# A change to a kernel

A Trainium2 kernel in raw Bass. Each change is traced through the code before it is run; then its result is given, and at the end why.

## The inputs

From the reference program:

~~~python
D_MODEL = 1024
BATCH = 1
SEQ = 256
DEPTH = 2
GRID_W = 64
NA_HEADS = 8
NA_HEAD_DIM = 64
NA_WIDTH = NA_HEADS * NA_HEAD_DIM
NA_WIN_ROWS = 8
NA_WIN_COLS = 16
NA_COL_BLOCK = NA_WIN_COLS
NA_KEY_COL_BLOCK = 2 * NA_WIN_COLS
DIFF_HEADS = 4
DIFF_HEAD_DIM = 64
DIFF_QK_WIDTH = DIFF_HEADS * 2 * DIFF_HEAD_DIM
DIFF_V_WIDTH = DIFF_HEADS * 2 * DIFF_HEAD_DIM
MLA_HEADS = 8
MLA_NOPE_DIM = 64
MLA_ROPE_DIM = 32
MLA_V_DIM = 64
MLA_Q_RANK = 384
MLA_KV_RANK = 256
MLA_WIDTH = MLA_HEADS * MLA_V_DIM
N_BRANCH = 3
BRANCH_WIDTH = 512
D_IN = 3 * NA_WIDTH + 2 * DIFF_QK_WIDTH + DIFF_V_WIDTH + MLA_Q_RANK + MLA_KV_RANK + MLA_ROPE_DIM + N_BRANCH * D_MODEL
D_FF = -(-8 * D_MODEL // (3 * 256)) * 256
ROPE_THETA = 500000.0
DIFF_ROT_DIM = DIFF_HEAD_DIM // 4
Q_BLOCK = 128
DN_ALPHA = (2 * DEPTH) ** 0.25
DN_BETA = (8 * DEPTH) ** -0.25
LN_EPS = 1e-5
RMS_EPS = 1e-6
CHUNK = 128
N_HEADS = 8
N_KV_HEADS = 2
HEAD_DIM = 64
GQA_GROUP = N_HEADS // N_KV_HEADS
SG_HEADS = 8
CONV_W = 3
def setup_inputs(seed=0):
    out = dict(first_inputs(seed))
    for name, value in second_inputs(seed + 1).items():
        if name != "x":
            out[name + "_2"] = value
    return out
def setup_inputs(seed=0):
    import zlib
    import numpy as np
    out = dict(_drawn_inputs(seed))
    spreads = {}
    factors = {'b_gate': 8.0,
     'na_rpb': 8.0,
     'diff_subln_g': 8.0,
     'mla_q_norm_g': 8.0,
     'mla_kv_norm_g': 8.0,
     'w_mla_qb': 3.157,
     'k_norm_g_2': 2.686,
     'sg_norm_g_2': 3.865,
     'conv_b_2': 3.826}
    for name, (base, spread) in spreads.items():
        noise = np.random.default_rng([zlib.crc32(name.encode()), seed]).standard_normal(out[name].shape)
        drawn = base * np.exp(spread * noise) if base else spread * noise
        out[name] = __import__('jax').numpy.asarray(drawn.astype(out[name].dtype))
    for name, factor in factors.items():
        out[name] = (out[name] * factor).astype(out[name].dtype)
    return out
~~~

## The kernel

This version passes the check below. Parts that the changes do not touch are left out, as marked.

~~~python
from contextlib import ExitStack
from collections import defaultdict, namedtuple
from itertools import chain
import math
import concourse.bass as bass
from concourse import mybir
F32 = mybir.dt.float32
F32R = mybir.dt.float32r
BF16 = mybir.dt.bfloat16
ALU = mybir.AluOpType
ACT = mybir.ActivationFunctionType
AX = mybir.AxisListType
P = 128
S = 256
D = 1024
DEPTH = 2
RING = 3
SPLIT = 4
PIECE = 2048
FF = 2816
FC = 256
NSTEP = FF // FC
NA_W, DIFF_W = 1536, 1536
MLA_Q, MLA_KV, MLA_R = 384, 256, 32
MLA_COL = NA_W + DIFF_W
PROJ = MLA_COL + MLA_Q + MLA_KV + MLA_R
# ... lines 27 to 30 left out
C = NA_W
# ... lines 32 to 67 left out
    def up(self, name, n=1):
        self[name] += n
        return self[name]
def ffn_names(b, L):
    seq = [((b, L, "up", 0), (PIECE, PIECE))]
# ... lines 73 to 75 left out
def gemm_names():
    seq = []
    for L in range(DEPTH):
        seq += [((1, L, "n", j), (PIECE, PIECE)) for j in range(3)]
        seq += [((1, L, "d", j), (PIECE, PIECE)) for j in range(2)]
# ... lines 81 to 89 stand in the diff
        seq += [((1, L, "b", 2, j), (PIECE,)) for j in range(2)]
        seq += [((1, L, "w", j), (PIECE, PIECE)) for j in range(2)]
        seq += ffn_names(1, L)
    for L in range(DEPTH):
# ... lines 94 to 97 left out
def spread(ap, shape, axis=1):
    return ap.unsqueeze(axis).broadcast_to(shape)
def build(nc, t, out):
    first, after, call, size = {}, {}, {}, []
    for name, pieces in gemm_names():
        first[name], after[name], call[name] = len(size), len(size) + len(pieces), len(call) + 1
# ... lines 104 to 106 left out
        ps = ctx.enter_context(nc.psum_tensor("ps", [P, 8, 512], F32))
# ... lines 108 to 120 left out
def sync_program(k):
    SP, t, m, s = k.nc.sync, k.t, k.m, k.s
    n = Count()
    def load_piece(src, kts, width, src2=None):
# ... lines 125 to 152 left out
        kt = 0
        for kts in sizes:
# ... lines 155 to 160 left out
    def out_of_psum(name):
        for th in range(2):
            bank, nth = k.bank[name, th]
            SP.wait_ge(k.free[bank], nth)
# ... lines 165 to 167 left out
    for L in range(DEPTH):
# ... lines 169 to 177 left out
        def load_branch(i):
            for j in range(2):
                load_block(t["w_branch"][L, i], (0, 4), j * 512, 512)
        for j in range(5):
            load_cols(j * 512, 512)
        load_cols(MLA_COL, MLA_Q)
# ... lines 184 to 194 stand in the diff
        load_gates(1)
        load_branch(1)
# ... lines 197 to 210 left out
    for L in range(DEPTH):
        w2 = t["w_in_2"][L].rearrange("(k p) n -> p k n", p=P)
        for c0, width in ((0, 512), (512, 256), (768, 512), (1280, 512)):
# ... lines 214 to 229 left out
def pool_program(k):
# ... lines 231 to 246 left out
    for th in range(2):
# ... lines 248 to 251 left out
    for L in range(DEPTH):
# ... lines 253 to 267 left out
    for L in range(DEPTH):
        for th in range(2):
# ... lines 270 to 275 left out
        PO.tensor_tensor(ssq[:, 1, :], ssq[:, 1, :], m.half[:, 0:10], ALU.pow).then_inc(s.rstd, 1)
# ... lines 277 to 279 left out
        for th in range(2):
            rsqrt(s.moments2, *rows(28 + th, 1), 1.0 / D, RMS_EPS)
def tensor_program(k):
# ... lines 283 to 289 stand in the diff
            w = c * width * len(outs(0))
            views.append([x[:, (i0 + i) % SPLIT, 0:w].rearrange("p (k n w) -> p k n w", k=c, w=width)
                          for x in (m.whi, m.wlo)])
        for th in ths:
            kt = kt0
# ... lines 295 to 304 stand in the diff
                        PE.matmul(o, ah, hi[:, j, b], start=first and kt == kt0, stop=False)
                    for b, o in enumerate(outs(th)):
# ... lines 307 to 317 left out
    def wide(banks, width):
        return lambda th: [ps[:, banks[th], 0:width]]
    def narrow(th):
        return [ps[:, 4 + 2 * th + b, :] for b in range(2)]
    xT, aT, bT = (m.xTh, m.xTl), (m.aTh, m.aTl), (m.bTh, m.bTl)
    def x_cols(kt, th):
        return m.x[:, th, kt * P:(kt + 1) * P]
    def gate_cols(kt, th):
        return m.gate[:, th, kt * P:(kt + 1) * P]
    def turn_quarter(src, th, n4):
        bank = ps[:, 4 + 2 * th + n4, :].rearrange("p (k s) -> p k s", k=4)
        for kt in range(4):
            mm = PE.transpose(bank[:, kt, :], src(4 * n4 + kt, th), m.ident[:])
        mm.then_inc(s.turned, 1)
        return n.up("turn_lo")
    def turn_normed(src):
        def turn(th):
            for n4 in range(2):
# ... lines 336 to 341 stand in the diff
            for kt in range(2 * b, min(2 * b + 2, nkt)):
                for th in range(2):
                    mm = PE.transpose(bank[:, kt % 2, th * P:(th + 1) * P], src(kt, th), m.ident[:])
            mm.then_inc(s.turned, 1)
    def half(name, th, kts, width, stat, toff=0, before=None):
        i0, b = k.first[name], n.up("halves") % 3
# ... lines 348 to 351 left out
        o, kt = ps[:, b, 0:width], 0
# ... lines 353 to 374 left out
    def chunk(name, kts, width, stat, toff=0, before=None):
        return chain(*[half(name, th, kts, width, stat, toff, before) for th in range(2)])
    def mark(point):
        k.seen[point] = (n["pieces"], len(k.halves))
    def out_of_psum(name):
        for th in range(2):
            bank, nth = k.bank[name, th]
            PE.wait_ge(k.free[bank], nth)
    def filler(stage, steps, share):
        def fill(*point, rest=False):
            taken = 0
            while rest or taken < share:
                width = next(steps, None)
                if width is None:
                    break
                taken += width
            mark(stage + point)
        return fill
    def turn_pair(g0, g, q, kk):
        if g0 + g:
            PE.wait_ge(s.qk_out, g0 + g)
        for j, c in enumerate((q, kk)):
            for th in range(2):
                mm = PE.transpose(ps[:, 6, j * S + th * P:j * S + (th + 1) * P], m.proj[:, th, c:c + P], m.ident[:])
        mm.then_inc(s.qk_turned, 1)
# ... lines 400 to 403 left out
        for th in range(2):
# ... lines 405 to 415 left out
        for kt in range(2):
# ... lines 417 to 423 left out
        for kt in range(2):
# ... lines 425 to 430 left out
    def attention(heads, pair, qcol, kcol, dk, vcol, dv, out_bank, begin=None, fill=None, free_out=None):
        per = 2 if pair else 1
        w = P if pair else dk
        g0, h0 = n.up("groups", heads // per) - heads // per, n.up("heads", heads) - heads
# ... lines 435 to 473 left out
        for i in range(heads + 3):
# ... lines 475 to 481 left out
            if fill:
                fill(i)
            if 2 <= i <= heads + 1:
# ... lines 485 to 516 stand in the diff
                down(c - 1)
                h_turn()
        down(NSTEP - 1)
    PE.wait_ge(s.par, 32)
    PE.transpose(ps[:, 0, 0:P], m.ident[:], m.ident[:])
    for L in range(DEPTH):
        def cols(*name):
# ... lines 524 to 537 stand in the diff
            mark((1, L, "n", i))
        g0, h0 = n.up("groups", 4) - 4, n.up("heads", 8) - 8
        p0, m0 = n.up("probs", 8) - 8, n.up("pairs", 4) - 4
        fill = filler((1, L, "na"), chain(cols("n", 2), cols("d", 0), cols("d", 1), chunk((1, L, "lq"), (4, 4), MLA_Q, xT),
# ... lines 542 to 546 left out
        for g in range(5):
# ... lines 548 to 558 left out
            if g == 1:
                out_of_psum((1, L, "n", 2))
# ... lines 561 to 572 stand in the diff
            if (th, kt) == (0, 0):
                PE.wait_ge(s.turn_lo, latents)
        def pairs_ready(m0):
            def ready(th, kt):
# ... lines 577 to 590 stand in the diff
                PE.wait_ge(s.turn_lo, latents)
            if g < 4:
                score_pair(g0, h0, g)
# ... lines 594 to 602 stand in the diff
                PE.wait_ge(s.probs_out, p0 + g)
                PE.wait_ge(s.pair_out, m_na + 4)
                if y0 + g - 1:
                    PE.wait_ge(s.heads_out, y0 + g - 1)
                for th in range(2):
                    for kt in range(2):
                        mm = PE.matmul(ps[:, 7, ((g - 1) % 2 * 2 + th) * P:((g - 1) % 2 * 2 + th + 1) * P],
# ... lines 610 to 631 stand in the diff
                for th in range(2):
                    mm = PE.transpose(ps[0:96, 6, j * S + th * P:j * S + (th + 1) * P], m.proj[:, th, c:c + 96], m.ident[:])
# ... lines 634 to 641 stand in the diff
                for h in (2 * g, 2 * g + 1):
                    PE.wait_ge(s.qk_out, g0 + h + 1)
                    PE.wait_ge(s.exped, h0 + 2 * g)
# ... lines 645 to 661 left out
        fill(5, 0, rest=True)
        for width in branch(2, 0, aT, pairs_ready(m0)):
# ... lines 664 to 673 left out
        for width in branch(2, 1, aT, half_way):
# ... lines 675 to 678 left out
        def merged_ready(th, kt):
            if (th, kt) == (0, 0):
                PE.wait_ge(s.turn_lo, turned[0])
            if (th, kt) == (0, 4):
                turned.append(turn_merged(1, 1))
# ... lines 684 to 693 stand in the diff
        def h_turn(ths=(0, 1)):
            b = ps[:, 2, :].rearrange("p (k s) -> p k s", k=2)
            PE.wait_ge(s.hidden, n.up("hidden"))
            for kt in range(2):
                for th in ths:
                    mm = PE.transpose(b[:, kt, th * P:(th + 1) * P], gate_cols(kt, th), m.ident[:])
# ... lines 700 to 706 stand in the diff
            n.up("normed", 4)
# ... lines 708 to 737 left out
        def conv_turn():
            PE.wait_ge(s.conv_up, n.up("conv_up"))
            if n["conv_up"] > 1:
                PE.wait_ge(s.conv_sum, n["conv_up"] - 1)
            turned = ps[:, 2:4, :].rearrange("p b (f s) -> p (b f) s", f=2)
            for f in range(4):
                for th in range(2):
# ... lines 745 to 751 stand in the diff
    n = Count()
    def split_to(pieces):
        while n["split"] < min(pieces, len(k.size)):
            i = n.up("split") - 1
            slot, w = i % RING, k.size[i]
            AC.wait_ge(k.raws[slot], 32 * (i // RING + 1))
            if i >= SPLIT:
                AC.wait_ge(s.w_used, i - SPLIT + 1)
            AC.activation(m.whi[:, i % SPLIT, 0:w], m.raw[:, slot, 0:w], ACT.Copy).then_inc(s.w_hi, 1)
    def split(times=1):
        split_to(n["split"] + times)
    def turn_hi_quarter(th, n4, scale=1.0):
        AC.wait_ge(s.turned, n.up("turned"))
        AC.activation(m.xTh[:, 4 * n4:4 * n4 + 4, th * P:(th + 1) * P],
                      ps[:, 4 + 2 * th + n4, :].rearrange("p (k s) -> p k s", k=4), ACT.Copy,
                      scale=scale).then_inc(s.turn_hi, 1)
    def turn_hi(th):
        for n4 in range(2):
            turn_hi_quarter(th, n4)
# ... lines 771 to 775 left out
    def evict(name, th):
        L, kind = name[1:3]
# ... lines 778 to 784 left out
        if kind in ("lq", "lkv"):
            c0, width, rank, col = (MLA_COL, MLA_Q, MLA_Q, 24) if kind == "lq" else (MLA_COL + MLA_Q, MLA_KV + MLA_R, MLA_KV, 26)
# ... lines 787 to 798 left out
        if kind == "kv":
            c0 = 768 + name[3] * 384
# ... lines 801 to 812 stand in the diff
            if p_free > 0:
                AC.wait_ge(s.probs_turned, p_free)
            for th in range(2):
                src = m.prob[:, h % 4, th, :] if biased else ps[:, 3 + h % 2, th * S:(th + 1) * S]
                e = AC.activation(m.prob[:, h % 4, th, :], src, ACT.Exp, bias=m.negm[:, h % 4, 1, th:th + 1], scale=scale,
                                  accum_out=m.rs[:, h, th:th + 1])
            e.then_inc(s.exped, 1)
    def probs_out(p0, i, m_free):
# ... lines 821 to 827 left out
    def blocks_hi(dst, nkt, bank0, koff=0, gain=None):
        for b in range((nkt + 1) // 2):
            kts = range(2 * b, min(2 * b + 2, nkt))
# ... lines 831 to 838 left out
    def attention(scale, step, heads=8):
        h0, r0 = n.up("heads", heads) - heads, n.up("rows", heads) - heads
# ... lines 841 to 855 left out
        return AC.activation(dst, src, ACT.Square, accum_out=m.small[:, col:col + 1])
    AC.dma_start(m.vec[:, 0:D], t["ln_g"][0:1, :].broadcast_to([P, D])).then_inc(s.vec, 16)
    AC.dma_start(m.vec[:, D:2 * D], t["ln_b"][0:1, :].broadcast_to([P, D])).then_inc(s.vec, 16)
# ... lines 859 to 866 stand in the diff
            catch(1, L, "n", i)
        h0, p0, m0 = n.up("heads", 8) - 8, n.up("probs", 8) - 8, n.up("pairs", 4) - 4
        catch(1, L, "na", 0, 0)
        for g in range(5):
# ... lines 871 to 873 left out
            if g == 0:
                AC.wait_ge(s.lam, L + 1)
                AC.activation(m.small[:, 6:8], m.small[:, 4:6], ACT.Exp).then_inc(s.lam_exp, 1)
# ... lines 877 to 881 left out
            catch(1, L, "na", g, 3)
# ... lines 883 to 911 stand in the diff
            if g < 4:
# ... lines 913 to 925 left out
        turn_hi_quarter(0, 0, 0.5)
# ... lines 927 to 935 stand in the diff
            if n["h_turned"]:
                AC.wait_ge(s.h_turned, n["h_turned"])
            AC.activation(m.gate[:, :, 0:FC], ps[:, 0:2, 0:FC], ACT.Tanh, scale=0.5).then_inc(s.up_in, 1)
        def up_in_half(c, th):
            if th:
                AC.wait_ge(s.w_used, k.after[1, L, "up", c])
# ... lines 942 to 944 left out
            AC.activation(m.gate[:, th, 0:FC], ps[:, th, 0:FC], ACT.Tanh, scale=0.5).then_inc(s.up_in, 1)
        def h_hi(t=slice(0, S)):
# ... lines 947 to 953 stand in the diff
        for c in range(1, NSTEP - 1):
            split()
            up_in(c)
# ... lines 957 to 972 stand in the diff
            else:
                AC.wait_ge(s.normed, 8 * DEPTH + 2 + 2 * th)
            sum_squares(m.proj[:, th, IN2:IN2 + D], m.x[:, th, :], th).then_inc(s.moments2, 1)
# ... lines 976 to 996 left out
        blocks_hi(m.xTh, 4, 2, koff=4, gain=lambda kt: m.pcol[:, 4 + kt:5 + kt])
        blocks_hi(m.xTh, 4, 0, gain=lambda kt: m.pcol[:, kt:kt + 1])
        split(2)
        for th in range(2):
# ... lines 1001 to 1040 left out
def vector_program(k):
    DV, m, s = k.nc.vector, k.m, k.s
    ps = m.ps
    n = Count()
    def then(i):
        i.then_inc(s.dve_step, 1)
        DV.wait_ge(s.dve_step, n.up("step"))
    def split_to(pieces):
        while n["split"] < min(pieces, len(k.size)):
            i = n.up("split") - 1
            slot, w = i % RING, k.size[i]
            DV.wait_ge(s.w_hi, i + 1)
            DV.tensor_tensor(m.wlo[:, i % SPLIT, 0:w], m.raw[:, slot, 0:w], m.whi[:, i % SPLIT, 0:w].bitcast(F32),
                             ALU.subtract).then_inc(s.w_lo, 1)
    def split(times=1):
        split_to(n["split"] + times)
    def stats(th, n4):
        b = DV.bn_stats(m.bn[:, th, n4, :], m.x[:, th, n4 * 512:n4 * 512 + 512])
# ... lines 1059 to 1067 stand in the diff
            DV.scalar_tensor_tensor(out=m.x[:, th, c], in0=m.x[:, th, c], scalar=m.small[:, th:th + 1],
                                    in1=m.vec[:, D + n4 * 512:D + n4 * 512 + 512], op0=ALU.mult,
                                    op1=ALU.add).then_inc(s.normed, 1)
    def turn_lo_quarter(th, n4, scale=1.0):
        h = m.xTh[:, 4 * n4:4 * n4 + 4, th * P:(th + 1) * P]
        DV.wait_ge(s.turn_hi, n.up("turn_hi"))
        DV.scalar_tensor_tensor(out=m.xTl[:, 4 * n4:4 * n4 + 4, th * P:(th + 1) * P],
                                in0=ps[:, 4 + 2 * th + n4, :].rearrange("p (k s) -> p k s", k=4), scalar=scale,
                                in1=h.bitcast(F32), op0=ALU.mult, op1=ALU.subtract).then_inc(s.turn_lo, 1)
    def turn_lo(th):
        for n4 in range(2):
            turn_lo_quarter(th, n4)
# ... lines 1080 to 1084 left out
    def out_of_psum(name):
        for th in range(2):
            bank, nth = k.bank[name, th]
            DV.wait_ge(k.free[bank], nth)
    def evict(name, th):
        L, kind = name[1:3]
# ... lines 1091 to 1110 left out
        if kind == "b":
            i, j = name[3:5]
            g = m.gate[:, th, (i > 0) * D + j * 512:(i > 0) * D + j * 512 + 512]
# ... lines 1114 to 1119 stand in the diff
                add = DV.tensor_tensor(both, both, g, ALU.add)
                if i == 2:
                    add.then_inc(s.merged, 1)
        if kind == "w":
            x = m.x[:, th, name[3] * 512:name[3] * 512 + 512]
            wait_sum(name, th)
# ... lines 1126 to 1137 stand in the diff
        for j in range(2):
            out_of_psum((1, L, "d", j))
        rotate(rows[:, :, :, 0:8], rows[:, :, :, 8:16], spread(m.rope[:, :, 0:8], [P, 2, 16, 8], 2),
               spread(m.rope[:, :, 8:16], [P, 2, 16, 8], 2), tq[0], tq[1]).then_inc(s.rotated, 1)
    def scale_latents(L):
        for name, col, wd, o in (("lq", MLA_COL, MLA_Q, 24), ("lkv", MLA_COL + MLA_Q, MLA_KV, 26)):
            out_of_psum((1, L, name))
            DV.wait_ge(s.rstd, n.up("rstd"))
            for th in range(2):
# ... lines 1147 to 1152 stand in the diff
    def maxima(h0, g, scale):
        for h in (2 * g, 2 * g + 1):
# ... lines 1155 to 1180 left out
        for th in range(2):
            a = DV.tensor_scalar(p2[:, th, :], p2[:, th, :], m.ri[:, 2 * g + 1, th:th + 1], None, ALU.mult)
        then(a)
        for th in range(2):
# ... lines 1185 to 1191 left out
    def blocks_lo(lo, hi, nkt, bank0, koff=0, gain=None):
# ... lines 1193 to 1206 left out
    def rotate(x1, x2, c, sn, tmp1, tmp2):
        DV.tensor_tensor(tmp1, x1, sn, ALU.mult)
        then(DV.tensor_tensor(tmp2, x2, sn, ALU.mult))
        DV.tensor_tensor(x1, x1, c, ALU.mult)
        then(DV.tensor_tensor(x2, x2, c, ALU.mult))
        DV.tensor_tensor(x1, x1, tmp2, ALU.subtract)
        return DV.tensor_tensor(x2, x2, tmp1, ALU.add)
    def attention(pair, dk, scale, step, heads=8):
        per = 2 if pair else 1
        w = P if pair else dk
        g0, h0 = n.up("groups", heads // per) - heads // per, n.up("heads", heads) - heads
        n.up("rows", heads)
        def qk_out(g):
            DV.wait_ge(s.qk_turned, g0 + g + 1)
            DV.tensor_copy(m.qk[0:w, g % 2, :], ps[0:w, 3, :]).then_inc(s.qk_out, 1)
# ... lines 1222 to 1234 left out
    def normalise():
        DV.wait_ge(s.mixed, n["rows"])
        then(DV.reciprocal(m.ri[:], m.rs[:]))
        for th in range(2):
# ... lines 1239 to 1241 left out
        a.then_inc(s.heads_out, 1)
    DV.memset(m.half[:], -0.5).then_inc(s.init, 1)
    DV.wait_ge(s.x_in, 16)
# ... lines 1245 to 1268 stand in the diff
        for g in range(5):
# ... lines 1270 to 1283 left out
            catch(1, L, "na", g, 3)
# ... lines 1285 to 1297 stand in the diff
                subtract_pair(h0, g - 1)
            if g < 4:
                maxima(h0, g, 0.125)
            if g < 3:
                qk_out(P, (g + 1) % 2)
# ... lines 1303 to 1337 stand in the diff
            if g < 4:
# ... lines 1339 to 1352 left out
        catch(1, L, "w", 2)
# ... lines 1354 to 1365 stand in the diff
            else:
                DV.wait_ge(s.th0_sum, k.call[name])
            DV.scalar_tensor_tensor(out=m.x[:, th], in0=m.x[:, th], scalar=ALPHA, in1=m.down[:, th], op0=ALU.mult,
                                    op1=ALU.add).then_inc(s.x_sum, 1)
            DV.wait_ge(s.x_sum, n.up("x_sum"))
        hid = m.gate[:, :, 0:FC]
        def hidden():
# ... lines 1373 to 1376 left out
        def hidden_half(th):
# ... lines 1378 to 1380 left out
            DV.scalar_tensor_tensor(out=h, in0=h, scalar=0.5, in1=ps[:, th, FC:2 * FC], op0=ALU.mult,
                                    op1=ALU.mult).then_inc(s.hidden, 1)
        def h_lo(t=slice(0, S)):
# ... lines 1384 to 1392 stand in the diff
        for c in range(1, NSTEP - 1):
            split()
            hidden()
# ... lines 1396 to 1415 stand in the diff
            for n4 in range(2):
                c = slice(n4 * 512, n4 * 512 + 512)
                DV.scalar_tensor_tensor(out=m.gate[:, th, c], in0=m.x[:, th, c], scalar=m.small[:, o + th:o + th + 1],
                                        in1=gain[:, c], op0=ALU.mult, op1=ALU.mult).then_inc(s.normed, 1)
    def rms_scale(dst, src, o):
        DV.wait_ge(s.rstd, n.up("rstd"))
        for th in range(2):
            a = DV.tensor_scalar(dst(th), src(th), m.small[:, o + th:o + th + 1], None, ALU.mult)
# ... lines 1424 to 1436 stand in the diff
        ssq = m.small[:, 32:52].rearrange("p (t h) -> p t h", t=2)
        DV.wait_ge(s.proj_out, 4 * L + 2)
        then(DV.tensor_tensor(sq, yh, yh, ALU.mult))
        DV.tensor_reduce(ssq, sq, AX.X, ALU.add).then_inc(s.moments2, 1)
        split()
        DV.wait_ge(s.rstd, n.up("rstd"))
        for th in range(2):
            a = DV.tensor_tensor(yh[:, th], yh[:, th], ssq[:, th, :].unsqueeze(2).broadcast_to([P, 10, 64]), ALU.mult)
        then(a)
        for th in range(2):
# ... lines 1447 to 1493 left out
        blocks_lo(m.xTl, m.xTh, 4, 2, koff=4, gain=lambda kt: m.pcol[:, 4 + kt:5 + kt])
        blocks_lo(m.xTl, m.xTh, 4, 0, gain=lambda kt: m.pcol[:, kt:kt + 1])
        split(2)
        def add_down(th, name):
            if th:
                DV.wait_ge(s.w_used, k.after[name])
            else:
                DV.wait_ge(s.th0_sum, k.call[name])
            DV.tensor_tensor(m.x[:, th], m.x[:, th], m.down[:, th], ALU.add).then_inc(s.x_sum, 1)
            n.up("x_sum")
        for th in range(2):
# ... lines 1505 to 1537 left out
        for th in range(2):
# ... lines 1539 to 1549 left out
    rope = np.concatenate(cs(8, 500000.0) + cs(16, 500000.0)
                          + [np.cos(ar), np.cos(ac), np.sin(ar), np.sin(ac)], 1).astype(np.float32)
# ... lines 1552 to 1566 left out
    def cols(a):
        return a.reshape(DEPTH, -1, P).transpose(0, 2, 1)
# ... lines 1569 to 1599 left out
~~~

## The check

Each version is built for the chip and then run in the instruction-level simulator with its race detector on. The run must end, and the outputs must be finite and agree with the reference within bounds. A version can fail by a data race, a semaphore race, a deadlock, NaN or inf, wrong values, a read of memory that it has not written, or a refusal by the build. The simulator fills memory that was never written with NaN and refuses most reads of bytes that still belong to an earlier tile. The race detector takes semaphore waits and drains, with what follows from them, as order. Queue order serves between TensorE's matmuls and transposes, except in the row-tile case below; on another engine it does not order a compute instruction's write after an earlier compute instruction's read, whatever the distance. It also counts as data races, when nothing orders them, two engines on one PSUM bank and 32-partition quadrant, reads included; two matmuls from different row tiles of one tiling mode into one bank and quadrant; and two Pool instructions in which different Q7 cores both read or both write the same 16 partitions, the cores being counted from each operand's start partition. A wait on an engine's compute instruction covers its earlier compute instructions. Most reads of SBUF or PSUM bytes last written under another tensor's name are refused, padding included.

## Change 1, to the kernel above

~~~diff
--- before.py
+++ after.py
@@ -81,9 +81,9 @@
         seq += [((1, L, "lq"), (4 * MLA_Q,) * 2), ((1, L, "lkv"), (4 * (MLA_KV + MLA_R),) * 2)]
         seq += [((1, L, "d", 2), (PIECE, PIECE))]
         seq += [((1, L, "g", 0, j), (PIECE, PIECE)) for j in range(2)]
-        seq += [((1, L, "b", 0, j), (PIECE,)) for j in range(2)]
         seq += [((1, L, "q", j), (3 * 384,)) for j in range(2)]
         seq += [((1, L, "kv", j), (2 * 512,)) for j in range(2)]
+        seq += [((1, L, "b", 0, j), (PIECE,)) for j in range(2)]
         seq += [((1, L, "g", 1, j), (PIECE, PIECE)) for j in range(2)]
         seq += [((1, L, "b", 1, j), (PIECE,)) for j in range(2)]
         seq += [((1, L, "g", 2, j), (PIECE, PIECE)) for j in range(2)]
@@ -184,11 +184,11 @@
         load_cols(MLA_COL + MLA_Q, MLA_KV + MLA_R)
         load_cols(5 * 512, 512)
         load_gates(0)
-        load_branch(0)
         for j in range(2):
             load_block(t["w_mla_qb"][L], (0, 3), j * 384, 384)
         for j in range(2):
             load_block(t["w_mla_kvb"][L], (0, 2), j * 512, 512)
+        load_branch(0)
         for j in range(2):
             out_of_psum((1, L, "g", 0, j))
         SP.dma_start(m.vec[:, 0:D], t["b_gate"][L:L + 1, 2 * D:3 * D].broadcast_to([P, D])).then_inc(s.gate_b2, 16)
@@ -283,7 +283,8 @@
     PE, m, s = k.nc.tensor, k.m, k.s
     ps = m.ps
     n = Count()
-    def gemm(name, kts, outs, width, stat, first=True, last=True, kt0=0, toff=0, turn=None, ths=(0, 1)):
+    def gemm(name, kts, outs, width, stat, first=True, last=True, kt0=0, toff=0, turn=None, ths=(0, 1),
+             parts=None, before=None):
         i0 = k.first[name]
         views = []
         for i, c in enumerate(kts):
@@ -295,10 +296,15 @@
             if turn:
                 PE.wait_ge(s.turn_lo, n["turn_lo"])
             for i, c in enumerate(kts):
+                if parts is not None and i not in parts:
+                    kt += c
+                    continue
                 hi, lo = views[i]
                 if th == 0:
                     PE.wait_ge(s.w_lo, i0 + i + 1)
                 for j in range(c):
+                    if before:
+                        before(th, kt)
                     ah = stat[0][:, toff + kt, th * P:(th + 1) * P]
                     al = stat[1][:, toff + kt, th * P:(th + 1) * P]
                     for b, o in enumerate(outs(th)):
@@ -336,6 +342,13 @@
                 PE.wait_ge(s.normed, n.up("normed"))
                 turn_quarter(src, th, n4)
         return turn
+    def turn_x(th, n4):
+        PE.wait_ge(s.normed, n.up("normed"))
+        x_lo[th, n4] = turn_quarter(x_cols, th, n4)
+    def x_ready(th, kt):
+        if kt in (0, 4):
+            PE.wait_ge(s.turn_lo, x_lo[th, kt // 4])
+    x_lo = {}
     def turn_blocks(src, nkt, bank0):
         for b in range((nkt + 1) // 2):
             bank = ps[:, bank0 + b, :].rearrange("p (k s) -> p k s", k=2)
@@ -485,32 +498,19 @@
                 turn_prob(i - 2)
             if i >= 3:
                 mix(i - 3)
-    def ffn(b, L, turn, h_turn, up_read, early):
-        def up(c, turn=None, ths=(0, 1)):
-            gemm((b, L, "up", c), (4, 4), wide((0, 1), 2 * FC), 2 * FC, xT, turn=turn, ths=ths)
-        def down(c, ths=(0, 1)):
-            if 0 in ths:
-                PE.wait_ge(s.h_lo, n.up("h_lo"))
-            gemm((b, L, "dn", c), (2,), narrow, 512, aT, first=c == 0, last=c == NSTEP - 1, ths=ths)
-        if b == 2:
-            turn(0)
+    def ffn(b, L, turn, h_turn, up_read):
+        def up(c, turn=None):
+            gemm((b, L, "up", c), (4, 4), wide((0, 1), 2 * FC), 2 * FC, xT, turn=turn)
+        def down(c):
+            PE.wait_ge(s.h_lo, n.up("h_lo"))
+            gemm((b, L, "dn", c), (2,), narrow, 512, aT, first=c == 0, last=c == NSTEP - 1)
+        turn(0)
         up(0, turn)
         h_turn()
         for c in range(1, NSTEP):
             up_read()
-            if b == 1 and c == NSTEP - 1:
-                up(c, ths=(0,))
-                down(c - 1, (0,))
-                up(c, ths=(1,))
-                h_turn((0,))
-                down(c, (0,))
-                down(c - 1, (1,))
-                h_turn((1,))
-                PE.wait_ge(s.h_lo, n.up("h_lo"))
-                down(c, (1,))
-                return
             up(c)
-            if early and c == NSTEP - 1:
+            if c == NSTEP - 1:
                 h_turn()
                 down(c - 1)
             else:
@@ -524,14 +524,14 @@
             return chunk((1, L, *name), (4, 4), 512, xT)
         def branch(i, j, stat, before=None):
             return chunk((1, L, "b", i, j), (4,), 512, stat, before=before)
-        turn = turn_normed(x_cols)
-        turn(0)
-        def x_ready(th, kt):
-            if kt == 0:
-                PE.wait_ge(s.turn_lo, n["turn_lo"])
+        if not L:
+            for n4 in range(2):
+                turn_x(0, n4)
         def x_ready_turn(th, kt):
-            if kt == 4:
-                turn(1)
+            x_ready(th, kt)
+            if kt == 7:
+                for n4 in range(2):
+                    turn_x(1, n4)
         for i, (j, th, before) in enumerate(((0, 0, x_ready), (1, 0, x_ready_turn), (0, 1, x_ready), (1, 1, None))):
             for width in half((1, L, "n", j), th, (4, 4), 512, xT, before=before):
                 pass
@@ -561,12 +561,19 @@
             if g:
                 mix_pair(p0, m0, g - 1, 1024)
         fill(5, 0, rest=True)
+        g0, h0 = n.up("groups", 4) - 4, n.up("heads", 8) - 8
+        m_na, p0, y0 = m0, n.up("probs", 4) - 4, 4 * L
+        PE.wait_ge(s.rotated, 2 * L + 1)
+        turn_pair(g0, 0, C, C + 512)
         for i, width in enumerate(cols("g", 0, 0)):
             if i in (4, 9, 15):
                 mark((1, L, "df", "pre", i))
-        PE.wait_ge(s.latent_out, 2 * L + 2)
-        turn_blocks(lambda kt, th: m.proj[:, th, MLA_COL + kt * P:MLA_COL + (kt + 1) * P], 3, 3)
-        turn_blocks(lambda kt, th: m.proj[:, th, MLA_COL + MLA_Q + kt * P:MLA_COL + MLA_Q + (kt + 1) * P], 2, 5)
+            if i == 4:
+                PE.wait_ge(s.latent_out, 2 * L + 2)
+                PE.wait_ge(s.exped, h0)
+                PE.wait_ge(s.probs_out, p0)
+                turn_blocks(lambda kt, th: m.proj[:, th, MLA_COL + kt * P:MLA_COL + (kt + 1) * P], 3, 3)
+                turn_blocks(lambda kt, th: m.proj[:, th, MLA_COL + MLA_Q + kt * P:MLA_COL + MLA_Q + (kt + 1) * P], 2, 5)
         n.up("turn_lo", 5)
         latents = n["turn_lo"]
         def latent_ready(th, kt):
@@ -577,14 +584,11 @@
                 if th == 0:
                     PE.wait_ge(s.pair_out, m0 + kt + 1)
             return ready
-        g0, h0 = n.up("groups", 4) - 4, n.up("heads", 8) - 8
-        m_na, p0, y0 = m0, n.up("probs", 4) - 4, 4 * L
-        steps = [cols("g", 0, 1)] + [branch(0, j, aT, pairs_ready(m_na)) for j in range(2)]
+        steps = [cols("g", 0, 1)]
         steps += [chunk((1, L, "q", j), (3,), 384, bT, before=latent_ready) for j in range(2)]
         steps += [chunk((1, L, "kv", j), (2,), 512, bT, toff=3, before=latent_ready) for j in range(2)]
+        steps += [branch(0, j, aT, pairs_ready(m_na)) for j in range(2)]
         fill = filler((1, L, "df"), chain(*steps), 1500)
-        PE.wait_ge(s.rotated, 2 * L + 1)
-        turn_pair(g0, 0, C, C + 512)
         fill(0, 0)
         for g in range(5):
             if g == 0:
@@ -594,9 +598,10 @@
             if g < 3:
                 turn_pair(g0, g + 1, C + P * (g + 1), C + 512 + P * (g + 1))
             fill(g, 1)
+            fill(g, 2)
             if g:
                 turn_probs(p0, g - 1, (2 * g - 2) % 4)
-            fill(g, 2)
+            fill(g, 3)
             if g == 1:
                 out_of_psum((1, L, "d", 2))
             if g:
@@ -610,22 +615,9 @@
                                        m.probT[:, (g - 1) % 2, kt * S + th * P:kt * S + (th + 1) * P],
                                        m.proj[:, kt, C + 1024 + P * (g - 1):C + 1024 + P * g], start=kt == 0, stop=kt == 1)
                 mm.then_inc(s.heads_mixed, 1)
-            fill(g, 3)
         fill(5, 0, rest=True)
-        for i, width in enumerate(cols("g", 1, 0)):
-            if i in (4, 9, 15):
-                mark((1, L, "ml", "pre", i))
-        PE.wait_ge(s.subln, L + 1)
-        turn_blocks(lambda kt, th: m.proj[:, th, C + 1024 + kt * P:C + 1024 + (kt + 1) * P], 4, 3)
-        n.up("turn_lo", 4)
-        diff = n["turn_lo"]
-        def diff_ready(th, kt):
-            if (th, kt) == (0, 0):
-                PE.wait_ge(s.turn_lo, diff)
         g0, h0 = n.up("groups", 8) - 8, n.up("heads", 8) - 8
         p0, m0 = n.up("probs", 8) - 8, n.up("pairs", 4) - 4
-        steps = [cols("g", 1, 1)] + [branch(1, j, bT, diff_ready) for j in range(2)] + [cols("g", 2, j) for j in range(2)]
-        fill = filler((1, L, "ml"), chain(*steps), 1700)
         def turn_latent(h):
             PE.wait_ge(s.qk_out, g0 + h)
             for j, c in enumerate((96 * h, 768 + 96 * h)):
@@ -634,8 +626,23 @@
             mm.then_inc(s.qk_turned, 1)
         PE.wait_ge(s.rotated, 2 * L + 2)
         turn_latent(0)
+        for i, width in enumerate(cols("g", 1, 0)):
+            if i in (4, 9, 15):
+                mark((1, L, "ml", "pre", i))
+            if i == 4:
+                turn_latent(1)
+            if i == 11:
+                PE.wait_ge(s.subln, L + 1)
+                PE.wait_ge(s.exped, h0)
+                turn_blocks(lambda kt, th: m.proj[:, th, C + 1024 + kt * P:C + 1024 + (kt + 1) * P], 4, 3)
+        n.up("turn_lo", 4)
+        diff = n["turn_lo"]
+        def diff_ready(th, kt):
+            if (th, kt) == (0, 0):
+                PE.wait_ge(s.turn_lo, diff)
+        steps = [cols("g", 1, 1)] + [branch(1, j, bT, diff_ready) for j in range(2)] + [cols("g", 2, j) for j in range(2)]
+        fill = filler((1, L, "ml"), chain(*steps), 1500)
         fill(0, 0)
-        turn_latent(1)
         PE.wait_ge(s.turn_lo, diff)
         for g in range(5):
             if g < 4:
@@ -684,10 +691,11 @@
                 PE.wait_ge(s.turn_lo, turned[2])
             if (th, kt) == (1, 0):
                 PE.wait_ge(s.turn_lo, turned[3])
-        def x_turn(th, kt):
-            if kt == 4:
-                turn(0)
-        for i, (j, th, before) in enumerate(((0, 0, merged_ready), (1, 0, None), (0, 1, merged_ready), (1, 1, x_turn))):
+        def w_turn(th, kt):
+            if kt == 2:
+                for n4 in range(2):
+                    turn_x(0, n4)
+        for i, (j, th, before) in enumerate(((0, 0, merged_ready), (1, 0, None), (0, 1, merged_ready), (1, 1, w_turn))):
             for width in half((1, L, "w", j), th, (4, 4), 512, xT, before=before):
                 pass
             mark((1, L, "w", 3 + i))
@@ -700,7 +708,44 @@
             mm.then_inc(s.h_turned, 1)
         for b in range(3):
             PE.wait_ge(k.free[b], used[b])
-        ffn(1, L, turn_normed(x_cols), h_turn, lambda: PE.wait_ge(s.hidden, n["hidden"]), False)
+        def up(c, ths=(0, 1), parts=None, before=None):
+            gemm((1, L, "up", c), (4, 4), wide((0, 1), 2 * FC), 2 * FC, xT, ths=ths, parts=parts, before=before)
+        def down(c, ths=(0, 1)):
+            gemm((1, L, "dn", c), (2,), narrow, 512, aT, first=c == 0, last=c == NSTEP - 1, ths=ths)
+        def up_turn(th, kt):
+            if (th, kt) == (0, 7):
+                turn_x(1, 0)
+            if (th, kt) == (1, 0):
+                turn_x(1, 1)
+            x_ready(th, kt)
+        def h_ready():
+            PE.wait_ge(s.h_lo, n.up("h_lo"))
+        end = NSTEP - 1
+        up(0, before=up_turn)
+        h_turn()
+        for c in range(1, end):
+            PE.wait_ge(s.hidden, n["hidden"])
+            up(c)
+            h_ready()
+            down(c - 1)
+            h_turn()
+        PE.wait_ge(s.hidden, n["hidden"])
+        up(end, (0,))
+        h_ready()
+        down(end - 1, (0,))
+        up(end, (1,), (0,))
+        h_turn((0,))
+        h_ready()
+        down(end, (0,))
+        up(end, (1,), (1,))
+        down(end - 1, (1,))
+        h_turn((1,))
+        if not L:
+            turn_x(0, 0)
+        h_ready()
+        down(end, (1,))
+        if not L:
+            turn_x(0, 1)
     for L in range(DEPTH):
         turn = turn_normed(gate_cols)
         if not L:
@@ -745,7 +790,7 @@
                     mm = PE.transpose(turned[:, f, th * P:(th + 1) * P],
                                       m.proj[:, 0, th * 512 + f * P:th * 512 + (f + 1) * P], m.ident[:])
             mm.then_inc(s.h_turned, 1)
-        ffn(2, L, turn_normed(gate_cols), conv_turn, lambda: PE.wait_ge(s.conv_up, n["conv_up"]), True)
+        ffn(2, L, turn_normed(gate_cols), conv_turn, lambda: PE.wait_ge(s.conv_up, n["conv_up"]))
 def scalar_program(k):
     AC, t, m, s = k.nc.scalar, k.t, k.m, k.s
     ps = m.ps
@@ -801,12 +846,17 @@
             wait_sum(name, th)
             AC.activation(m.proj[:, th, c0:c0 + 384].rearrange("p (h e) -> p h e", e=96)[:, :, 0:64],
                           o.rearrange("p (h e) -> p h e", e=P)[:, :, 0:64], ACT.Copy).then_inc(s.k_out, 1)
-    def catch(*point):
+    def catch(*point, ahead=SPLIT):
         pieces, halves = k.seen[point]
-        for name, th in k.halves[n["halves"]:halves]:
-            evict(name, th)
+        ended = k.halves[n["halves"]:halves]
         n["halves"] = halves
-        split_to(pieces + SPLIT)
+        for name, th in ended:
+            if name[2] != "g":
+                evict(name, th)
+        split_to(pieces + ahead)
+        for name, th in ended:
+            if name[2] == "g":
+                evict(name, th)
     def exp_pair(h0, p_free, g, scale, biased=False):
         for h in (2 * g, 2 * g + 1):
             AC.wait_ge(s.negm, h0 + h + 1)
@@ -859,8 +909,9 @@
     AC.wait_ge(s.init, 1)
     AC.activation(m.small[:, 60:61], m.half[:, 0:1], ACT.Exp)
     for L in range(DEPTH):
-        split_to(k.first[1, L, "n", 0] + SPLIT)
-        turn_hi(0)
+        if not L:
+            split_to(2)
+            turn_hi(0)
         catch(1, L, "n", 0)
         turn_hi(1)
         for i in (1, 2, 3):
@@ -883,29 +934,36 @@
             if g:
                 pair_hi(m0, g - 1)
         catch(1, L, "na", 5, 0)
-        for i in (4, 9, 15):
-            catch(1, L, "df", "pre", i)
+        catch(1, L, "df", "pre", 4)
         blocks_hi(m.bTh, 3, 3, gain=lambda kt: m.pcol[:, kt:kt + 1])
         blocks_hi(m.bTh, 2, 5, koff=3, gain=lambda kt: m.pcol[:, 3 + kt:4 + kt])
+        for i in (9, 15):
+            catch(1, L, "df", "pre", i)
         h0, p0 = n.up("heads", 8) - 8, n.up("probs", 4) - 4
         catch(1, L, "df", 0, 0)
         for g in range(5):
             if g < 4:
                 exp_pair(h0, p0 + g - 1, g, 0.125)
             catch(1, L, "df", g, 1)
+            catch(1, L, "df", g, 2)
             if g:
                 probs_out(p0, g - 1, 0)
-            catch(1, L, "df", g, 2)
+            catch(1, L, "df", g, 3)
             if g:
                 AC.wait_ge(s.heads_mixed, n.up("diff"))
+                for th in range(2):
+                    q = AC.activation(m.gate[:, th, D + 896:2 * D], ps[:, 7, ((g - 1) % 2 * 2 + th) * P:((g - 1) % 2 * 2 + th + 1) * P],
+                                      ACT.Square, accum_out=m.small[:, 15 + 4 * th + g:16 + 4 * th + g])
+                if g == 4:
+                    q.then_inc(s.moments, 1)
                 AC.activation(m.proj[:, :, C + 1024 + P * (g - 1):C + 1024 + P * g],
                               ps[:, 7, (g - 1) % 2 * S:((g - 1) % 2 + 1) * S].rearrange("p (t d) -> p t d", t=2),
                               ACT.Copy).then_inc(s.heads_out, 1)
-            catch(1, L, "df", g, 3)
         catch(1, L, "df", 5, 0)
-        for i in (4, 9, 15):
+        for i in (4, 9):
             catch(1, L, "ml", "pre", i)
         blocks_hi(m.bTh, 4, 3, gain=lambda kt: m.pcol[:, 6:7])
+        catch(1, L, "ml", "pre", 15)
         h0, p0, m0 = n.up("heads", 8) - 8, n.up("probs", 8) - 8, n.up("pairs", 4) - 4
         catch(1, L, "ml", 0, 0)
         for g in range(5):
@@ -927,9 +985,12 @@
         catch(1, L, "w", 2)
         for th, n4 in ((1, 0), (0, 1), (1, 1)):
             turn_hi_quarter(th, n4, 0.5)
-        for i in (3, 4, 5):
+        up0 = k.first[1, L, "up", 0]
+        for i in (3, 4):
             catch(1, L, "w", i)
+        catch(1, L, "w", 5, ahead=SPLIT - 1)
         turn_hi(0)
+        split_to(up0 + 2)
         catch(1, L, "w", 6)
         def up_in(c):
             AC.wait_ge(s.w_used, k.after[1, L, "up", c])
@@ -947,7 +1008,7 @@
             AC.wait_ge(s.h_turned, n.up("h_turned"))
             AC.activation(m.aTh[:, 0:2, t], ps[:, 2, :].rearrange("p (k s) -> p k s", k=2)[:, :, t], ACT.Copy).then_inc(s.h_hi, 1)
         turn_hi(1)
-        split()
+        split_to(up0 + 5)
         up_in(0)
         split()
         h_hi()
@@ -957,16 +1018,23 @@
             split()
             h_hi()
             split()
+        later = k.after[1, L, "dn", NSTEP - 1]
         up_in_half(NSTEP - 1, 0)
-        split()
         h_hi(slice(0, P))
+        split_to(later + 1)
         up_in_half(NSTEP - 1, 1)
+        split_to(later + 2)
         h_hi(slice(P, S))
+        if not L:
+            turn_hi_quarter(0, 0)
+        split_to(later + 3)
+        if not L:
+            turn_hi_quarter(0, 1)
     def squares(o, src):
         sum_squares(m.proj[:, 0, IN2:IN2 + 512], src(0), o)
         sum_squares(m.proj[:, 1, IN2:IN2 + 512], src(1), o + 1).then_inc(s.moments2, 1)
     for L in range(DEPTH):
-        split(3)
+        split_to(k.first[2, L, "in", 0] + 4)
         for th in range(2):
             if L:
                 AC.wait_ge(s.x_sum, 2 * DEPTH + 4 * L - 1 + th)
@@ -1059,9 +1127,10 @@
         if n4:
             then(b)
             DV.bn_aggr(m.mv[:, th, :], m.bn[:, th, :, :].rearrange("p a b -> p (a b)")).then_inc(s.moments, 1)
-    def apply(th):
-        DV.wait_ge(s.rstd, n.up("rstd"))
-        for n4 in range(2):
+    def apply(th, n4s=(0, 1)):
+        if 0 in n4s:
+            DV.wait_ge(s.rstd, n.up("rstd"))
+        for n4 in n4s:
             c = slice(n4 * 512, n4 * 512 + 512)
             then(DV.scalar_tensor_tensor(out=m.x[:, th, c], in0=m.x[:, th, c], scalar=m.mv[:, th, 0:1], in1=m.vec[:, c],
                                          op0=ALU.subtract, op1=ALU.mult))
@@ -1114,6 +1183,8 @@
             wait_sum(name, th)
             DV.wait_ge(s.gate_tanh, 12 * L + 4 * i + 2 * j + th + 1)
             DV.scalar_tensor_tensor(out=g, in0=g, scalar=1.0, in1=o, op0=ALU.add, op1=ALU.mult).then_inc(free, 1)
+            if (i, j) == (0, 0):
+                rotate_latent(L, th)
             if i:
                 both = m.gate[:, th, j * 512:j * 512 + 512]
                 DV.wait_ge(free, nth)
@@ -1126,12 +1197,12 @@
             DV.scalar_tensor_tensor(out=x, in0=x, scalar=ALPHA, in1=o, op0=ALU.mult, op1=ALU.add).then_inc(free, 1)
             DV.wait_ge(free, nth)
             stats(th, name[3])
-    def catch(*point):
+    def catch(*point, ahead=SPLIT):
         pieces, halves = k.seen[point]
         for name, th in k.halves[n["halves"]:halves]:
             evict(name, th)
         n["halves"] = halves
-        split_to(pieces + SPLIT)
+        split_to(pieces + ahead)
     def rotate_diff(L):
         rows = m.proj[:, :, C:C + 1024].rearrange("p t (h d) -> p t h d", d=64)
         tq = [m.gate[:, :, D + i * P:D + (i + 1) * P].rearrange("p t (h d) -> p t h d", h=16) for i in range(2)]
@@ -1147,6 +1218,22 @@
                 y = m.proj[:, th, col:col + wd]
                 a = DV.tensor_scalar(y, y, m.small[:, o + th:o + th + 1], None, ALU.mult)
             a.then_inc(s.latent_out, 1)
+    def rotate_latent(L, part):
+        qf = m.proj[:, :, 0:768].rearrange("p t (h e) -> p t h e", e=96)
+        kf = m.proj[:, :, 768:1536].rearrange("p t (h e) -> p t h e", e=96)
+        kr = m.proj[:, :, PROJ - MLA_R:PROJ]
+        cs, sn = m.rope[:, :, 16:32], m.rope[:, :, 32:48]
+        tq = [m.gate[:, :, D + 512 + i * P:D + 512 + (i + 1) * P].rearrange("p t (h d) -> p t h d", h=8) for i in range(2)]
+        if not part:
+            for j in range(2):
+                out_of_psum((1, L, "q", j))
+            rotate(qf[:, :, :, 64:80], qf[:, :, :, 80:96], spread(cs, [P, 2, 8, 16], 2), spread(sn, [P, 2, 8, 16], 2),
+                   tq[0], tq[1])
+        else:
+            tk = [m.gate[:, :, D + 768 + i * 16:D + 784 + i * 16] for i in range(2)]
+            then(rotate(kr[:, :, 0:16], kr[:, :, 16:32], cs, sn, tk[0], tk[1]))
+            DV.tensor_copy(kf[:, 0, :, 64:96], spread(kr[:, 0, :], [P, 8, 32]))
+            DV.tensor_copy(kf[:, 1, :, 64:96], spread(kr[:, 1, :], [P, 8, 32])).then_inc(s.rotated, 1)
     def qk_out(rows, buf):
         DV.wait_ge(s.qk_turned, n.up("groups"))
         DV.tensor_copy(m.qk[0:rows, buf, :], ps[0:rows, 6, :]).then_inc(s.qk_out, 1)
@@ -1245,24 +1332,26 @@
     for th in range(2):
         for n4 in range(2):
             stats(th, n4)
-    DV.wait_ge(s.vec, 32)
-    apply(0)
     for L in range(DEPTH):
         n0 = k.first[1, L, "n", 0]
-        split_to(n0 + 2)
-        turn_lo(0)
-        apply(1)
-        split_to(n0 + SPLIT)
+        if not L:
+            DV.wait_ge(s.vec, 32)
+            apply(0)
+            split_to(n0 + 1)
+            turn_lo(0)
+            split_to(n0 + 3)
+            apply(1)
+            split_to(n0 + 4)
         turn_lo(1)
-        catch(1, L, "n", 0)
-        catch(1, L, "n", 1)
+        for i in (0, 1):
+            catch(1, L, "n", i)
         lv = m.gate[:, 0, 0:256].rearrange("p (a b d) -> p a b d", a=2, b=2)
         lp = m.gate[:, 1, 0:128].rearrange("p (a d) -> p a d", a=2)
         DV.wait_ge(s.lay, 64 * (L + 1))
         then(DV.tensor_tensor(lp, lv[:, :, 0, :], lv[:, :, 1, :], ALU.mult))
         DV.tensor_reduce(m.small[:, 4:6], lp, AX.X, ALU.add).then_inc(s.lam, 1)
-        catch(1, L, "n", 2)
-        catch(1, L, "n", 3)
+        for i in (2, 3):
+            catch(1, L, "n", i)
         h0, p0 = n.up("heads", 8) - 8, n.up("probs", 8) - 8
         qk_out(P, 0)
         catch(1, L, "na", 0, 0)
@@ -1285,13 +1374,14 @@
             if g:
                 pair_lo(g - 1)
         catch(1, L, "na", 5, 0)
-        for i in (4, 9, 15):
-            catch(1, L, "df", "pre", i)
-        blocks_lo(m.bTl, m.bTh, 3, 3, gain=lambda kt: m.pcol[:, kt:kt + 1])
-        blocks_lo(m.bTl, m.bTh, 2, 5, koff=3, gain=lambda kt: m.pcol[:, 3 + kt:4 + kt])
         h0 = n.up("heads", 8) - 8
         n.up("probs", 4)
         qk_out(P, 0)
+        catch(1, L, "df", "pre", 4)
+        blocks_lo(m.bTl, m.bTh, 3, 3, gain=lambda kt: m.pcol[:, kt:kt + 1])
+        blocks_lo(m.bTl, m.bTh, 2, 5, koff=3, gain=lambda kt: m.pcol[:, 3 + kt:4 + kt])
+        for i in (9, 15):
+            catch(1, L, "df", "pre", i)
         catch(1, L, "df", 0, 0)
         for g in range(5):
             if g:
@@ -1303,35 +1393,20 @@
             for i in (1, 2, 3):
                 catch(1, L, "df", g, i)
         catch(1, L, "df", 5, 0)
-        y = m.proj[:, :, C + 1024:C + 1536].rearrange("p t (h d) -> p t h d", d=P)
-        sq = m.gate[:, :, D:D + 512].rearrange("p t (h d) -> p t h d", d=P)
-        ss = m.small[:, 16:24].rearrange("p (t h) -> p t h", t=2)
-        DV.wait_ge(s.heads_out, 4 * L + 4)
-        then(DV.tensor_tensor(sq, y, y, ALU.mult))
-        DV.tensor_reduce(ss, sq, AX.X, ALU.add).then_inc(s.moments, 1)
-        catch(1, L, "ml", "pre", 4)
-        qf = m.proj[:, :, 0:768].rearrange("p t (h e) -> p t h e", e=96)
-        kf = m.proj[:, :, 768:1536].rearrange("p t (h e) -> p t h e", e=96)
-        kr = m.proj[:, :, PROJ - MLA_R:PROJ]
-        cs, sn = m.rope[:, :, 16:32], m.rope[:, :, 32:48]
-        tq = [m.gate[:, :, D + 512 + i * P:D + 512 + (i + 1) * P].rearrange("p t (h d) -> p t h d", h=8) for i in range(2)]
-        for j in range(2):
-            out_of_psum((1, L, "q", j))
-        then(rotate(qf[:, :, :, 64:80], qf[:, :, :, 80:96], spread(cs, [P, 2, 8, 16], 2), spread(sn, [P, 2, 8, 16], 2),
-                    tq[0], tq[1]))
-        then(rotate(kr[:, :, 0:16], kr[:, :, 16:32], cs, sn, tq[0][:, :, 0, :], tq[1][:, :, 0, :]))
-        DV.tensor_copy(kf[:, 0, :, 64:96], spread(kr[:, 0, :], [P, 8, 32]))
-        DV.tensor_copy(kf[:, 1, :, 64:96], spread(kr[:, 1, :], [P, 8, 32])).then_inc(s.rotated, 1)
-        catch(1, L, "ml", "pre", 9)
-        DV.wait_ge(s.rstd, n.up("rstd"))
-        DV.tensor_tensor(y, y, ss.unsqueeze(3).broadcast_to([P, 2, 4, P]), ALU.mult).then_inc(s.subln, 1)
-        catch(1, L, "ml", "pre", 15)
-        blocks_lo(m.bTl, m.bTh, 4, 3, gain=lambda kt: m.pcol[:, 6:7])
         h0 = n.up("heads", 8) - 8
         n.up("probs", 8)
         qk_out(96, 0)
+        catch(1, L, "ml", "pre", 4)
+        qk_out(96, 1)
+        catch(1, L, "ml", "pre", 9)
+        y = m.proj[:, :, C + 1024:C + 1536].rearrange("p t (h d) -> p t h d", d=P)
+        ss = m.small[:, 16:24].rearrange("p (t h) -> p t h", t=2)
+        DV.wait_ge(s.heads_out, 4 * L + 4)
+        DV.wait_ge(s.rstd, n.up("rstd"))
+        DV.tensor_tensor(y, y, ss.unsqueeze(3).broadcast_to([P, 2, 4, P]), ALU.mult).then_inc(s.subln, 1)
+        blocks_lo(m.bTl, m.bTh, 4, 3, gain=lambda kt: m.pcol[:, 6:7])
+        catch(1, L, "ml", "pre", 15)
         catch(1, L, "ml", 0, 0)
-        qk_out(96, 1)
         for g in range(5):
             if g:
                 normalise_pair(h0, g - 1)
@@ -1354,12 +1429,14 @@
         for th, n4 in ((1, 0), (0, 1), (1, 1)):
             turn_lo_quarter(th, n4, 0.5)
         catch(1, L, "w", 3)
+        up0 = k.first[1, L, "up", 0]
         catch(1, L, "w", 4)
         DV.wait_ge(s.ln_in, 32 * (L + 1))
         apply(0)
-        catch(1, L, "w", 5)
+        catch(1, L, "w", 5, ahead=SPLIT - 1)
         turn_lo(0)
-        catch(1, L, "w", 6)
+        catch(1, L, "w", 6, ahead=0)
+        split_to(up0 + 2)
         def add_down(th, name):
             if th:
                 DV.wait_ge(s.w_used, k.after[name])
@@ -1384,9 +1461,13 @@
             DV.wait_ge(s.h_hi, n.up("h_hi"))
             DV.tensor_tensor(m.aTl[:, 0:2, t], ps[:, 2, :].rearrange("p (k s) -> p k s", k=2)[:, :, t],
                              m.aTh[:, 0:2, t].bitcast(F32), ALU.subtract).then_inc(s.h_lo, 1)
+        def sum_stats(th):
+            add_down(th, (1, L, "dn", NSTEP - 1))
+            for n4 in range(2):
+                stats(th, n4)
         apply(1)
         turn_lo(1)
-        split()
+        split_to(up0 + 5)
         hidden()
         split()
         h_lo()
@@ -1396,20 +1477,28 @@
             split()
             h_lo()
             split()
+        later = k.after[1, L, "dn", NSTEP - 1]
         hidden_half(0)
-        split()
         h_lo(slice(0, P))
+        split_to(later + 1)
+        sum_stats(0)
         hidden_half(1)
+        DV.wait_ge(s.vec, 32 * (L + 2))
+        apply(0, (0,))
         h_lo(slice(P, S))
-        split(2)
-        for th in range(2):
-            add_down(th, (1, L, "dn", NSTEP - 1))
+        apply(0, (1,))
+        if not L:
+            turn_lo_quarter(0, 0)
+        split_to(later + 2)
+        if L:
+            sum_stats(1)
+        else:
+            add_down(1, (1, L, "dn", NSTEP - 1))
+            turn_lo_quarter(0, 1)
             for n4 in range(2):
-                stats(th, n4)
-            if th == 0:
-                DV.wait_ge(s.vec, 32 * (L + 2))
-                apply(0)
-    apply(1)
+                stats(1, n4)
+        split_to(later + 3)
+        apply(1)
     def rms_x(gain, o):
         for th in range(2):
             DV.wait_ge(s.rstd, n.up("rstd"))
@@ -1424,13 +1513,13 @@
         a.then_inc(s.sg_out, 1)
     for L in range(DEPTH):
         i0 = k.first[2, L, "in", 0]
-        split_to(i0 + 1)
+        split_to(i0 + 2)
         DV.wait_ge(s.par, 32 + 48 * (L + 1))
         rms_x(m.brow[:, 0:D], 0)
         turn_lo(0)
-        split_to(i0 + 2)
+        split_to(i0 + 3)
         turn_lo(1)
-        split_to(i0 + 7)
+        split_to(i0 + 8)
         y = m.proj[:, :, 0:640]
         yh = y.rearrange("p t (h d) -> p t h d", d=64)
         sq = m.gate[:, :, 0:640].rearrange("p t (h d) -> p t h d", d=64)
~~~

### Trace

1. The hunks, in order.
   - gemm_names and SP: the "b",0 pieces and `load_branch(0)` move behind "q" and "kv".
   - PE gemm: gains `parts` and `before`.
   - PE: new `turn_x`, `x_ready`, `x_lo` (banks 4..7, `normed`, `turn_lo`). `ffn` becomes block 2 only, and block 1 gets its own up/down sequence.
   - PE n phase: x turns for th 1 move to kt 7 of the second half; th 0 turns only at L = 0.
   - PE df/ml: turn_blocks move inside the "g" loops (banks 3..5), turn_pair and turn_latent (bank 6) move earlier, and the steps are reordered.
   - PE w phase: `w_turn` at kt 2.
   - ACT: `catch` gets `ahead` and evicts "g" last; diff squares go to gate D+896:2D and small 16..23 and increment `moments`; split targets change.
   - DV: `apply` by quarter, `rotate_latent` inside eviction of ("b",0,0), new split targets, `sum_stats`, and reordered first lines of each layer.

2. Order of pieces. Names now give g0, q0, q1, kv0, kv1, b00, b01, g1. SP issues load_gates(0), two q blocks, two kv blocks, load_branch(0). These match one for one.

3. Can ACT's late "g" eviction block SP? SP waits for g(0,0) and g(0,1) to leave PSUM after issuing b01. In df, fill takes three 512 steps each time (1536 ≥ 1500). The 16 steps of g(0,1) end in the sixth fill, which then takes three 384 steps, one half of q0. Then `split_to(pieces + 4)` reaches at most q0, q1, kv0, kv1, and b00 if q0 is already counted. All of these are issued before SP's wait, so this closes. For g(2,·) SP's waits lie in omitted lines 197 to 210 and are not judged.

4. Diff squares. For g = 1..4, columns 15+4·th+g are 16..19 and 20..23, which is `ss`. The scratch D+896:2D is clear of tq (D+512:D+768) and tk (D+768:D+800) of rotate_latent. Bank 7 is read only after `heads_mixed`. PE's next write there waits `heads_out` y0+g-1, incremented after the squares, so bank 7 never has two engines. The scratch is 128 wide, as the source is. This closes.

5. rotate_latent. Is q in place? DV reaches ("b",0,0) after the q and kv halves in `k.halves`, and `out_of_psum((1, L, "q", j))` waits for both q halves. Part 0 writes columns 64:96 of each q head; part 1 writes the rotary columns of k. `rotated` is on the last copy, which covers DV's earlier instructions. PE's `PE.wait_ge(s.rotated, 2 * L + 2)` precedes turn_latent(0). How the 0:64 part of k is ordered with PE depends on omitted eviction lines.

6. turn_blocks. At i = 4 of the df prelude PE waits `latent_out`, `exped` h0 and `probs_out` p0 before banks 3..5. ACT and DV both catch "pre" 4 and then do the blocks. Scores at g = 0 wait `turn_lo` latents. In ml, mark 9 precedes i == 11; ACT runs blocks_hi after catch 9, and DV produces `subln` after catch 9. The orders agree.

7. `normed` counts. At L = 0 the applies give 1..4, the w phase 5..6, up_turn 7..8, the end of the layer 9..12. PE takes turn_x(0,0)=9 and (0,1)=10 at the tail of layer 0, and (1,0)=11, (1,1)=12 in layer 1's n phase. At the end of layer 1 the values are 17..20, which fits ACT's `8 * DEPTH + 2 + 2 * th` = 18, 20. This closes.

8. Start of the n phase at L = 0. Each "n",j has two pieces, kts (4, 4). Half (j=0, th=0) uses pieces 1 and 2 (counting from 1), half (j=1, th=0) uses 3 and 4. PE issues turn_x(1,·) inside the latter at `if kt == 7`, after kt 4, 5, 6 have used piece 4. DV runs split_to(1), turn_lo(0), split_to(3), apply(1), `split_to(n0 + 4)`, then turn_lo(1). ACT gets pieces 3 and 4 from catch n 0. So piece 4 is ready before DV waits for the th 1 turn. L = 0 goes through.

9. The same phase at L = 1. `later = k.after[1, L, "dn", NSTEP - 1]` is a cumulative piece count. Half-names list "n" of layer 1 next; with dn 10 last in the FFN list (its body is omitted, but down(10) is the last GEMM), later equals n0 of layer 1. The tail of layer 0 on DV ends with `split_to(later + 3)` and `apply(1)`: pieces 1 to 3 of the n phase have w_lo, piece 4 has not. Layer 1 begins on DV with `n0 = ...`, then `if not L:`, whose body holds `split_to(n0 + 4)` and is skipped, then `turn_lo(1)`.

10. What does that turn_lo(1) need? turn_lo_quarter(1, 0) does `DV.wait_ge(s.turn_hi, n.up("turn_hi"))`. ACT's turn_hi_quarter(1, 0) waits `turned`, from PE's turn_quarter(x_cols, 1, 0). At L = 1 the only PE call for it before the n phase ends is in x_ready_turn at kt == 7 of half (j=1, th=0). The tail of layer 0 turns only (0,0) and (0,1), and DV has consumed those with its two turn_lo_quarter calls.

11. Can PE reach kt 7? It passes kt 4, whose low weights are in the second piece of "n",1, piece n0+4. The only producer of that w_lo is DV's split_to, and DV is at turn_lo(1) with its count at n0+3. The body of `half` at lines 353 to 374 is omitted, but gemm shows the protocol, `PE.wait_ge(s.w_lo, i0 + i + 1)`; here that is n0+4. Multiplying with wlo before it is written would be a fault anyway.

12. Could another instruction of DV supply it? The next split is in catch(1, 1, "n", 0), behind turn_lo(1) in DV's program. The Trainium skill says the VectorE queue is strict FIFO, so nothing later overtakes the wait. ACT's catch does produce w_hi of piece 4, but w_hi is not w_lo. The cycle: DV waits for ACT's turn_hi, ACT for PE's transposes, PE for DV's w_lo n0+4. It depends on no timing.

13. Remaining places. The FFN tail of layer 0: PE turn_x(0,0) waits normed 9, from apply(0,(0,)), before h_ready for the last half. DV does apply(0,(0,)) before h_lo(P:S), so no cycle there. Block 2's `split_to(i0 + 2)` followed by rms_x only moves a split forward.

14. Weighing. The orders of df, ml and the FFN tail close where they are printed. The start of layer 1 has a three-engine cycle on every schedule, because the fourth low split is under `if not L`. Nothing earlier is found to fail, so the run is expected to stop there in a deadlock.

Verdict before the run: it deadlocks (chance of passing: 8 in 100).

### Result

The version deadlocked.

~~~text
DeadlockException: Deadlock detected!
simulate(): machine quiescent with 31 timeline(s) still parked — deadlock:
  core 0 I-11532: parked on SemWait { wait: SyncWait { sync_type: semaphore, id: 128, ant_name: Some("turn_hi"), wait_mode: sem_ge_imm, wait_value: Some(24), wait_reg: None }, receive_overhead_ns: 7 }
  core 0 I-2552: parked on SemWait { wait: SyncWait { sync_type: semaphore, id: 104, ant_name: Some("w_lo"), wait_mode: sem_ge_imm, wait_value: Some(79), wait_reg: None }, receive_overhead_ns: 12 }
  core 0 I-8184: parked on SemWait { wait: SyncWait { sync_type: semaphore, id: 104, ant_name: Some("w_lo"), wait_mode: sem_ge_imm, wait_value: Some(79), wait_reg: None }, receive_overhead_ns: 0 }
  core 0 I-8743: parked on SemWait { wait: SyncWait { sync_type: semaphore, id: 123, ant_name: Some("moments"), wait_mode: sem_ge_imm, wait_value: Some(10), wait_reg: None }, receive_overhead_ns: 35 }
[cut]
~~~

## Trying a fix

Steps 9 to 12 found this cycle. The printed pieces give 75 per layer in block 1, so n0 = 75 and `w_lo` 79 is n0 + 4; `turn_hi` 24 is DV's `turn_lo(1)` in layer 1. `moments` 10 is likely Pool, downstream; the list is cut.

~~~diff
--- before.py
+++ after.py
@@ -1342,5 +1342,5 @@
             split_to(n0 + 3)
             apply(1)
-            split_to(n0 + 4)
+        split_to(n0 + 4)
         turn_lo(1)
         for i in (0, 1):
~~~

Layer 1 now writes low piece n0 + 4 before `turn_lo(1)`. Its high half comes from ACT's `catch(1, L, "n", 0)`, which needs only the first half-GEMM, whose two pieces and th 0 turns were finished in layer 0's tail. Layer 0 keeps its order, and no count changes. The remaining risk is a race or a wrong value that the deadlock hid, in layer 1's tail, block 2 or left-out lines; passing is more likely than not. Chance of passing: 77 in 100.

The patched version passed the check.

The run confirms the repair: layer 1 gets past its start, and nothing the deadlock hid fails the check; the patched version was not run on a chip. The patch cures the fault and gives up no part of the change. "The printed pieces give 75" is too strong: 42 are printed in `gemm_names`, and the FFN's 33 rest partly on the left-out body of `ffn_names`.

## Why change 1 failed

The rule: a split that PE needs before it issues a transpose must stand, in Vector's program, ahead of the wait that depends on that transpose. It follows from Vector's program order. Before the change, `split_to(n0 + SPLIT)` ran in both layers ahead of `turn_lo(1)`. A chip would likely hang as well (not run): the waits are in the program, and the Trainium skill's "Debugging Trainium Hangs" lists unsatisfiable semaphore waits as a cause.

The trace in hindsight. Step 9 decided it, finding that layer 1 skips `split_to(n0 + 4)`; steps 10 to 12 hold and closed the ring. Step 9 took "dn" 10 as last in the FFN list, whose body is left out, and step 11 took the wait inside `half` from `gemm`; the parked `w_lo` 79 bears out both. Step 3 used step widths that lie in left-out code, and step 5 left the order of the k columns open. The failing run went through both places in layer 0 before it stopped at the start of layer 1, and the patched version, in which both places are unchanged, passed.

To carry over. When a transpose is moved later inside a GEMM, or a split is moved or put under a condition, recount for each layer which weight pieces are split before each engine's next wait, and compare that with the pieces PE uses before it issues the transpose.
